# A change to a kernel

A Trainium2 kernel in raw Bass. Each change is traced through the code before it is run; then its result is given, and at the end why.

## The inputs

From the reference program:

~~~python
D_MODEL = 1024
BATCH = 1
SEQ = 256
DEPTH = 2
HEAD_DIM = 64
N_SB = 6
N_DSA = 6
N_IDX = 8
IDX_DIM = 64
TOPK_MAX = 256
N_HG = 4
HG_DK = 128
HG_DV = 64
D_FF = 4 * D_MODEL
ROPE_THETA = 500000.0
ROT_DIM = HEAD_DIM // 4
Q_BLOCK = 128
HG_CHUNK = 64
EPS = 1e-6
F_MIN = 1e-12
NEG = -1e30
W_SB = N_SB * HEAD_DIM
W_DSA = N_DSA * HEAD_DIM
W_HF = N_HG * HG_DK
W_HV = N_HG * HG_DV
IDX_SCALE = (IDX_DIM * N_IDX) ** -0.5
SPLITS = (W_SB, W_SB, W_SB,
          W_DSA, HEAD_DIM, HEAD_DIM,
          N_IDX * IDX_DIM, IDX_DIM, N_IDX,
          W_HF, W_HF, W_HV, W_HV,
          D_MODEL, D_MODEL, D_MODEL)
D_IN = sum(SPLITS)
DEPTH_2 = 1
MEM_LEN = 256
GRID_W = 64
NA_HEADS = D_MODEL // (2 * HEAD_DIM)
NA_WIN_ROWS = 8
NA_WIN_COLS = 16
DIL_PAIRS = ((128, 1), (512, 4), (2048, 16))
DIL_GROUPS = len(DIL_PAIRS)
DIL_HEADS_PER_GROUP = D_MODEL // (4 * HEAD_DIM)
DIL_HEADS = DIL_GROUPS * DIL_HEADS_PER_GROUP
DIL_BLOCK = 128
MEM_HEADS = 4
T5_BUCKETS = 32
T5_MAX_DIST = 1024
def setup_inputs(seed=0):
    out = dict(first_inputs(seed))
    for name, value in second_inputs(seed + 1).items():
        if name != "x":
            out[name + "_2"] = value
    return out
def setup_inputs(seed=0):
    import zlib
    import numpy as np
    out = dict(_drawn_inputs(seed))
    spreads = {}
    factors = {'norm_mix': 3.234,
     'qn_dsa': 5.829,
     'kn_dsa': 6.961,
     'hgrn_lb': 3.562,
     'hgrn_onorm': 4.469,
     'g_mix_2': 8.0,
     'qk_gain_2': 4.251,
     't5_table_2': 4.041,
     'g_mem_2': 8.0,
     'b_r1_2': 64.0,
     'b_r2_2': 34.768,
     'na_rpb_2': 4.558,
     'g_ffn_2': 8.0}
    for name, (base, spread) in spreads.items():
        noise = np.random.default_rng([zlib.crc32(name.encode()), seed]).standard_normal(out[name].shape)
        drawn = base * np.exp(spread * noise) if base else spread * noise
        out[name] = jnp.asarray(drawn.astype(out[name].dtype))
    for name, factor in factors.items():
        out[name] = (out[name] * factor).astype(out[name].dtype)
    return out
~~~

## The kernel

This version passes the check below. Parts that the changes do not touch are left out, as marked.

~~~python
import math
from contextlib import ExitStack
import numpy as np
import concourse.bass as bass
from concourse import mybir
F32 = mybir.dt.float32
U32 = mybir.dt.uint32
ALU = mybir.AluOpType
ACT = mybir.ActivationFunctionType
AX = mybir.AxisListType
P = 128
T = 256
NT = T // P
D = 1024
KD = D // P
# ... lines 16 to 20 left out
N_SB, N_DSA, N_IDX, N_HG, HG_DV, HG_CHUNK = 6, 6, 8, 4, 64, 64
# ... lines 22 to 59 left out
FM = {n: (n, w - 1) for n, _, w in PROJ[-4:]}
# ... lines 61 to 78 left out
        for kind, v in (("dl", u), ("dn", u - 1), ("dt", u - 2), ("dp", u - 3)):
# ... lines 80 to 84 left out
def block2_steps():
# ... lines 86 to 92 left out
    def w(n, i, *ks):
        return [("w", n, i, k) for k in ks]
# ... lines 95 to 104 left out
    fill = {6: w(0, 0, 4), 7: w(0, 1, 4), 8: w(0, 0, 5), 9: w(0, 1, 5)}
    for k in range(4):
        fill[10 + 2 * k], fill[11 + 2 * k] = w(0, 0, k), w(0, 1, k)
    for u in range(6, 19):
# ... lines 109 to 115 stand in the diff
PRODUCTS = ("m1", "m4", "m5", "m2", "m7", "m3", "m6")
ADDS = {"m1": ((0, 0, 1), (1, 1, 1)), "m4": ((0, 0, 1), (1, 0, 1)), "m5": ((0, 0, -1), (0, 1, 1)),
        "m2": ((1, 0, 1), (1, 1, -1)), "m7": ((0, 0, 1),), "m3": ((0, 1, 1), (1, 1, 1)), "m6": ((1, 1, 1),)}
DOWN_THERE = (("m7", "m2"), ("m3", "m6"))
# ... lines 120 to 153 left out
    at = 0
# ... lines 155 to 171 left out
class Banks:
# ... lines 173 to 175 left out
        self.turn, self.long_turn, self.ring = 0, 0, RING
        self.at = {}
# ... lines 178 to 185 left out
    def give_at(self, key, b, told=True):
        assert key not in self.at, key
        self.at[key] = (b, self.uses[b], self.fulls[b] if told else None)
        self.uses[b] += 1
        self.fulls[b] += told
    def bank(self, key):
        return self.at[key][0]
    def full(self, key):
        b, _, f = self.at[key]
        return self.full_sem[b], f + 1
    def freed(self, key):
        b, u, _ = self.at[key]
        return self.free_sem[b], u + 1
    def before(self, key):
        b, u, _ = self.at[key]
        return self.free_sem[b], u
def build(nc, a, out):
    ctx = ExitStack()
    with ctx:
        ctx.enter_context(nc.allow_non_contiguous_dma(reason="parameter columns of a few KiB"))
        def sb(name, shape, dt=F32):
            return ctx.enter_context(nc.sbuf_tensor(name, shape, dt))
        def sem(name):
            return ctx.enter_context(nc.semaphore(name))
# ... lines 210 to 245 left out
        ident = c_(P)
# ... lines 247 to 251 left out
        wr = c_(KD, 36)
# ... lines 253 to 325 left out
        M.at = REGION - 4096
# ... lines 327 to 387 left out
        wslot += [Cutter(region, at_live, slot_at(j)).cut(KD, 512) for j in range(SLOTS, HALVES)]
# ... lines 389 to 392 left out
        S = Cutter(region, at_six + 4096 + P, at_six)
# ... lines 394 to 399 left out
        psum = [ctx.enter_context(nc.psum_tensor(f"bank{b}", [P, 512], F32)) for b in range(8)]
        NA_ROW = NA_HEADS * 15 * 31
        kv_dram = nc.dram_tensor("mem_kv_rows", [P, NT * 512], F32, kind="Internal").ap()
        na_dram = nc.dram_tensor("na_bias_rows", [GRID, NA_ROW], F32, kind="Internal").ap()
        t5_row_dram = nc.dram_tensor("t5_rows", [12, 512], F32, kind="Internal").ap()
        t5_dram = nc.dram_tensor("t5_bias_rows", [12, P, 512], F32, kind="Internal").ap()
        gate_dram = nc.dram_tensor("gate_rows", [N_EXP, T], F32, kind="Internal").ap()
        bank_full = [sem(f"bank{b}_full") for b in range(8)]
        bank_free = [sem(f"bank{b}_free") for b in range(8)]
        slot_full = [sem(f"slot{j}_full") for j in range(MSLOTS)]
        (x_late_loaded, first_half_loaded, down_chunk_used, consts_loaded, x_loaded, first_loaded, eps_set, act_step, dve_step, ss_ready, ffn_squared, ffn_summed,
         rs_ready, diag_ready, log1p_ready, exp_z_ready, sp_ready, sba_ready, head_sums, head_std, R_ready, sig_ready, f_ready,
         logf_ready, level_exponents, level_exps, level_ready, o_sums, o_std, og_ready, rel_used, rowmax_ready,
         exps_ready, probs_ready, probsT_used, gates_ready, mix_ready, hid_ready, lb_shifted, lb_exps,
# ... lines 414 to 420 stand in the diff
             "logf_ready level_exponents level_exps level_ready o_sums o_std og_ready rel_used rowmax_ready "
             "exps_ready probs_ready probsT_used gates_ready mix_ready hid_ready lb_shifted lb_exps "
             "mem_loaded kv_stored kv_loaded dense_turned dense_hT t5_loaded t5_masked t5_stored t5_copied bias_loaded seg_squared seg_sums seg_std seg_normed "
# ... lines 424 to 430 stand in the diff
        NCH = len(chunks)
        chunk_at = {c[0]: n for n, c in enumerate(chunks)}
        arrive, slot_total = [], [0] * MSLOTS
        for n, c in enumerate(chunks):
# ... lines 435 to 445 left out
        bk = Banks(bank_full, bank_free)
# ... lines 447 to 449 left out
        def give_turns(l, name, half):
            for j in (2 * half, 2 * half + 1):
                bk.give((l, name, j))
        def seven_chunk(c):
            return c if c in FM else ("g", c)
        for l in range(DEPTH):
            if l == 0:
                give_turns(l, "hT", 0)
# ... lines 458 to 581 left out
        for st in B2:
# ... lines 583 to 594 left out
            elif st[0] == "dl":
                if st[1] == DIL_UNITS:
                    bk.ring = 4
                    bk.turn = bk.bank((2, "p", P_ORDER[-1], 1)) + 1
# ... lines 599 to 606 left out
            elif st[0] == "w" and st[3] == WO_FIRST:
                _, n, i, _ = st
                if n == 0:
                    bk.give_at((2, "wo", 0, i), 4 + i)
                else:
                    bk.give((2, "wo", 1, i))
            elif st[0] == "th":
                bk.ring = RING
                give_turns(2, "h2T", 0)
        for n in range(2):
# ... lines 617 to 623 stand in the diff
        for pair in range(4):
            bk.give_at((2, "xg", 0, pair), FIRST_GATHERS[pair])
        for r in range(4):
            bk.give_at((2, "y", r), 4 + r)
        exp_last, n_used = [], 0
        for q in range(QUADS):
            for j in range(2):
                bk.give_at((2, "up", q, j), 2 + j)
# ... lines 632 to 638 left out
                if j == 0:
                    bk.give_at((2, "put", q), 0)
            if q + 1 < QUADS:
                for n in range(2):
                    bk.give_at((2, "xg", q + 1, n), n)
            bk.give_at((2, "turn", q), 2)
            for n in range(2):
                bk.give_at((2, "eo", q, n), 3 - n)
# ... lines 647 to 665 left out
        norms = [(x, x_there[0], (0, "hT"), g_mix[:, 0, :], hR, junk_mix),
# ... lines 667 to 672 left out
        N_MIX, N_MEM, N_MLP, N_P, N_FFN = (0, 3), 1, (2, 4), 5, 6
# ... lines 674 to 728 left out
        def load_chunk(queue, m):
# ... lines 730 to 732 left out
            if j != HALVES:
                flat = wslot[j].rearrange("p k n -> p (k n)")
                dst = flat.rearrange("p (e f) -> p e f", e=4)
            g, piece = c // 4, c % 4
            if by_expert(q, g):
# ... lines 738 to 741 left out
                src = rows.rearrange("p (e f) -> p e f", e=4)
            elif g < 2 and q == 0:
                w = a[("w1_2", "w3_2")[g]][0, es].rearrange("e (c k p) n -> p c e k n", p=P, c=4)
                dst = dst.rearrange("p e (k n) -> p e k n", k=2)
                for e in range(4):
                    queue.dma_start(dst[:, e], w[:, piece, e]).then_inc(exp_arrive[m][0], 16)
                return
            elif g < 2:
                w = a[("w1_2", "w3_2")[g]][0, es].rearrange("e (p c k) n -> p e c (k n)", p=P, c=4)
                src = w[:, :, piece, :]
            else:
                src = a["w2_2"][0, es].rearrange("e (p k) n -> p e k n", p=P)[:, :, piece, :]
            if m == QUADS * QCH - 1:
                for n, loaded in ((0, exp_arrive[m][0]), (1, last_half_loaded)):
                    cs = slice(512 * n, 512 * n + 512)
                    for h in range(2):
                        queue.dma_start(two_halves[h][:, :, cs], src[:, 2 * h:2 * h + 2, cs]).then_inc(loaded, 16)
                return
            if j != HALVES:
                queue.dma_start(dst, src).then_inc(exp_arrive[m][0], 16)
            else:
                for h in range(2):
                    if h and m < MSLOTS:
                        queue.wait_ge(*bk.full((2, "router", NT - 1)))
                    queue.dma_start(two_halves[h], src[:, 2 * h:2 * h + 2, :]).then_inc(exp_arrive[m][0], 16)
        def load_expert(queue, q, ex):
            src = a[("w1_2", "w3_2", "w2_2")[q % 3]][0, bass.ds(ex, 1), :, :].rearrange("e (k p) n -> p (e k) n", p=P)
            dst = wslot[q]
            if q % 3 == 2:
                dst = dst.rearrange("p k n -> p (k n)").rearrange("p (k n) -> p k n", k=4)
            queue.dma_start(dst, src).then_inc(slot_full[q], 16)
        def load_expert_chunks(queue):
            for m in range(QUADS * QCH):
# ... lines 775 to 787 left out
                else:
                    queue.wait_ge(*bk.freed((2, "pair", KD - 1)))
# ... lines 790 to 792 left out
        def _(sp):
# ... lines 794 to 804 left out
            for n, (key, l, name, r0, kt, c0, w) in enumerate(chunks):
# ... lines 806 to 814 left out
                if name == "w_br":
                    k = 0
                    for part, kk in (("w_br_sb", 3), ("w_br_dsa", 3), ("w_br_hgrn", 2)):
                        src = a[part][l, :, c0:c0 + w].rearrange("(k p) n -> p k n", p=P)
                        sp.dma_start(s[:, k:k + kk, 0:w], src).then_inc(arrive[n][0], 16)
# ... lines 820 to 827 left out
                else:
                    src = a[name][l, r0:r0 + kt * P, c0:c0 + w].rearrange("(k p) n -> p k n", p=P)
                    sp.dma_start(s[:, 0:kt, 0:w], src).then_inc(arrive[n][0], 16)
# ... lines 831 to 851 left out
        def _(pool):
# ... lines 853 to 873 left out
            for r in range(2):
                for h in range(NA_HEADS):
                    src = bass.AP(tensor=na_dram.tensor, offset=(h * rows + 5 - r) * cols + 15,
                                  ap=[[NA_ROW - 1, GRID], [cols, 6], [1, GRID]])
                    pool.dma_start(na_bias[64 * r:64 * r + 64, h, :, :], src).then_inc(bias_loaded, 16)
            for h in range(12):
                src = bass.AP(tensor=t5_dram.tensor, offset=h * P * 512 + 127, ap=[[511, P], [1, 384]])
                pool.dma_start(dil_bias[:, h, :], src).then_inc(bias_loaded, 16)
# ... lines 882 to 886 left out
        def _(pe):
            mm, turn = nc.tensor.matmul, nc.tensor.transpose
            def bank_of(key):
                if bk.at[key][1]:
                    pe.wait_ge(*bk.before(key))
                return psum[bk.bank(key)]
            def full(ins, key):
                ins.then_inc(bank_full[bk.bank(key)], 1)
# ... lines 895 to 905 left out
            def turn_half(n, half):
                src, there, (l, name), _, _, _ = norms[n]
                for w in there[half]:
                    pe.wait_ge(*w)
                for j in (2 * half, 2 * half + 1):
                    b = bank_of((l, name, j))
                    for k in (2 * j, 2 * j + 1):
                        for i in range(NT):
                            c = T * (k % 2) + P * i
                            t = turn(b[:, c:c + P], src[:, i, k * P:(k + 1) * P], ident)
                    full(t, (l, name, j))
            def turned(n, half):
                l, name = norms[n][2]
                wait_freed([(l, name, j) for j in (2 * half, 2 * half + 1)])
# ... lines 920 to 925 left out
            def token_major(key, w, act, i, halves=(0, 1)):
                b, cols = bank_of(key) if 0 in halves else psum[bk.bank(key)], w.shape[2]
                for k in range(4 * halves[0], 4 * halves[-1] + 4):
                    t = mm(b[:, 0:cols], act(k)[:, i * P:(i + 1) * P], w[:, k, :],
                           start=(k == 0), stop=(k == KD - 1))
                if 1 in halves:
                    full(t, key)
# ... lines 933 to 944 left out
            def h_tile(k):
                return hT[:, k, :]
# ... lines 947 to 1009 left out
            def p_product(c, m):
# ... lines 1011 to 1019 left out
                if n == 2 and c == P_SEVENS[0]:
                    pe.wait_ge(p_row_sums, 1)
                if 2 <= n < 6:
                    pe.wait_ge(p_quarter_sums, 4 * P_SEVENS.index(c) + n - 1)
# ... lines 1024 to 1031 left out
            def wo_product(l, n, m):
# ... lines 1033 to 1038 left out
                if n == 0 and m == "m2":
                    pe.wait_ge(mix_ready, KD * l + 8)
                weight, row = {"m5": (1, 1), "m6": (2, 2), "m7": (3, 3), "m3": (4, 0), "m4": (0, 4)}.get(m, (0, 0))
                if weight:
                    pe.wait_ge(wo_quarter_sums, 8 * l + 4 * n + weight)
                if n == 0 and row:
                    pe.wait_ge(wo_row_sums, 4 * l + row)
# ... lines 1046 to 1078 left out
            for l in range(DEPTH):
# ... lines 1080 to 1104 left out
                for s in MIX:
# ... lines 1106 to 1196 left out
                    elif kind == "hj":
                        pe.wait_ge(rows_copied, 2 * l + 2)
                        full(mm(bank_of(key)[:, 0:T], turned_ident, hv[:, 1, :], start=True, stop=True), key)
                    elif kind == "ho":
                        pe.wait_ge(rows_copied, 2 * l + 2)
# ... lines 1202 to 1234 left out
                pe.wait_ge(mix_ready, KD * l + 4)
# ... lines 1236 to 1258 left out
                pe.wait_ge(up_sums_ready, 8 * l + 1)
                pe.wait_ge(h_sums_ready, 4 * l + 1)
# ... lines 1261 to 1268 left out
                pe.wait_ge(h_sums_ready, 4 * l + 4)
# ... lines 1270 to 1272 left out
                for c in range(1, 8):
                    arrived((l, ("up", c)))
                    pe.wait_ge(up_sums_ready, 8 * l + c + 1)
# ... lines 1276 to 1280 left out
                for c4 in range(8):
                    arrived((l, ("down", c4)))
                    pe.wait_ge(*hid_done(l, 17 + 2 * c4))
                    pe.wait_ge(sums_ready, 8 * l + c4 + 1)
# ... lines 1285 to 1289 left out
                    for m in PRODUCTS:
                        key, (left, right) = (l, "down", m), factors[m]
                        b = bank_of(key) if c4 == 0 else psum[bk.bank(key)]
                        if c4 == 7 and m == PRODUCTS[-1]:
                            turn_half(N_P if l == DEPTH - 1 else N_MIX[l + 1], 0)
                        for t2 in range(2):
                            t = mm(b[:, :], left[:, t2, :], right[:, t2, :],
                                   start=(c4 == 0 and t2 == 0), stop=(c4 == 7 and t2 == 1))
                        if c4 == 7:
                            full(t, key)
# ... lines 1300 to 1305 stand in the diff
                    _, c, i, half = st
                    w = arrived((2, ("p", c))) if i == 0 and half == 0 else slot(chunk_at[(2, ("p", c))])
                    token_major((2, "p", c, i), w, h_tile, i, (half,))
                elif kind == "ps":
                    p_product(st[1], st[2])
                elif kind == "pt":
# ... lines 1312 to 1316 left out
                    for j in range(2):
                        buf, col = tiles2[2 * c2 + j]
                        for i in range(NT):
                            t = turn(b[:, T * j + i * P:T * j + (i + 1) * P], buf[:, i, col:col + P], ident)
                    full(t, (2, "pt", c2))
                elif kind in ("dl", "dt", "dp"):
                    if st == ("dl", 0):
                        wait_freed([(2, "pt", c2) for c2 in range(4, 10)])
                    elif st == ("dp", 0):
                        pe.wait_ge(p_rows_copied, 3)
# ... lines 1327 to 1334 left out
                elif kind == "w":
# ... lines 1336 to 1339 left out
                    b = bank_of(key) if k == WO_FIRST else psum[bk.bank(key)]
                    if n == 0 and i == 0:
                        wait_freed([(2, "pair", PAIR_ORDER.index(k))])
                    t = mm(b[:, :], oT2(k)[:, i * P:(i + 1) * P], slot(chunk_at[(2, ("wo", n))])[:, k, :],
                           start=(k == WO_FIRST), stop=(k == WO_LAST))
                    if k == WO_LAST:
# ... lines 1346 to 1369 stand in the diff
            mm(b[:, 32:64], ones, chosen[:, 0, :], start=True, stop=False)
            t = mm(b[:, 32:64], before, chosen[:, 1, :], start=False, stop=True)
            full(t, (2, "rank"))
            b = bank_of((2, "count"))
            mm(b[:, 0:32], ones, chosen[:, 0, :], start=True, stop=False)
            full(mm(b[:, 0:32], ones, chosen[:, 1, :], start=False, stop=True), (2, "count"))
            spin(7, 256)
            pe.wait_ge(h_rows_ready, 2)
            x_rows = x[:, :, :].rearrange("p i (m k) -> p i k m", k=KD)
            def turn_tables():
                pe.wait_ge(gates_made, 1)
                b = bank_of((2, "gateT"))
                for i in range(NT):
                    t = turn(b[0:N_EXP, i * P:(i + 1) * P], fine[2][:, i, :], ident)
                full(t, (2, "gateT"))
            def turn_puts(q):
                pe.wait_ge(put0_ready, q + 1)
                b = bank_of((2, "put", q))
                for i in range(NT):
                    t = turn(b[:, P * i:P * i + P], pick[:, i, :], ident)
# ... lines 1390 to 1437 left out
            for q in range(QUADS):
# ... lines 1439 to 1473 left out
                wait_freed([(2, "turn", q)])
                for c in range(4):
# ... lines 1476 to 1484 left out
                    for n in range(2):
                        if n and c == 3 and q == QUADS - 1:
                            pe.wait_ge(last_half_loaded, 32)
# ... lines 1488 to 1541 left out
        def _(act):
# ... lines 1543 to 1548 left out
            def read(key):
                act.wait_ge(*bk.full(key))
                return psum[bk.bank(key)]
            def free(ins, key):
                ins.then_inc(bank_free[bk.bank(key)], 1)
            def norm(n):
# ... lines 1555 to 1568 left out
                else:
                    link(t)
                    A_(sd[:, n, :], ss[:, n, :], ACT.Sqrt, bias=eps_c, scale=1.0 / D).then_inc(ss_ready, 1)
            def seg_square(j):
                buf, col, nh, g, sc, c = segments[j]
                w = nh * HD
                for i in range(NT):
# ... lines 1576 to 1578 left out
                    for cc in range(col // 512, (col + w - 1) // 512 + 1):
                        if cc in P_SEVENS:
                            act.wait_ge(p_rows_copied, P_SEVENS.index(cc) + 1)
# ... lines 1582 to 1585 left out
                src = buf[:, :, col:col + w]
                dst = (squares if j else mem_squares)[:, 0:NT * w].rearrange("p (i f) -> p i f", i=NT)
                A_(dst, src, ACT.Square).then_inc(seg_squared, 1)
            def seg_sqrt(j):
                nh = segments[j][2]
                act.wait_ge(seg_sums, j + 1)
                A_(seg_sd[:, :, 0:nh], seg_ss[:, :, 0:nh], ACT.Sqrt, bias=eps_c, scale=1.0 / HD).then_inc(seg_std, 1)
# ... lines 1593 to 1616 left out
            def row_m1(l, c):
                A_(row_corners[:, 6, :], read((l, "ty0", c))[:, 0:256], ACT.Copy).then_inc(row_m1_copied, 1)
# ... lines 1619 to 1621 left out
            for l in range(DEPTH):
# ... lines 1623 to 1631 left out
                A_(sd14, ss14, ACT.Sqrt, bias=eps_c, scale=1.0 / HD).then_inc(head_std, 1)
# ... lines 1633 to 1635 left out
                t.then_inc(rows_copied, 1)
# ... lines 1637 to 1645 left out
                t.then_inc(rows_copied, 1)
                for i in range(NT):
                    A_(hsg[i], four[:, 1, i, :], ACT.Sigmoid, scale=r_[i]).then_inc(sig_ready, 1)
# ... lines 1649 to 1658 left out
                for s in MIX:
# ... lines 1660 to 1664 left out
                    elif kind == "gc":
                        A_(gate_corners[s[2]][:, 6, :], read((l, "gy") + s[1:])[:, 0:P], ACT.Copy).then_inc(seven_m1_copied, 1)
                    elif kind == "gf":
                        c, t2 = s[1:]
                        act.wait_ge(*bk.freed((l, "gy", c, t2)))
                        dst = fT if c in FM else gT[:, 4 * c:4 * c + 4, :]
# ... lines 1671 to 1678 left out
                    elif kind == "hq":
                        m = s[1]
                        if m < 2:
                            act.wait_ge(row_corners_used, l + 1)
# ... lines 1683 to 1689 left out
                    elif kind == "rt" and s[1] % 2 == 0:
                        if s[1] == 0:
                            act.wait_ge(row_corners_used, l + 1)
                        free(A_(RT[:, s[1], :], read(key)[:, 0:T], ACT.Copy), key)
                    elif kind == "z":
# ... lines 1695 to 1698 left out
                        A_(two, two, ACT.Exp, scale=-1.0).then_inc(exp_z_ready, 1)
# ... lines 1700 to 1731 left out
                    elif kind == "on":
                        act.wait_ge(o_sums, l + 1)
                        A_(sd8, ss8, ACT.Sqrt, bias=eps_c, scale=1.0 / HD).then_inc(o_std, 1)
# ... lines 1735 to 1738 left out
                for n in range(2):
                    if n:
                        act.wait_ge(wo_added, 2 * l + 1)
                    A_(row_corners[:, 6, :], read((l, "ty0", "wo", n))[:, 0:256], ACT.Copy).then_inc(wo_m1_copied, 1)
                norm(N_MLP[l])
                tiles = hid.rearrange("p (c f t) n -> p c t f n", f=2, t=2)
                for n in range(16):
                    c, t2 = n // 2, n % 2
                    A_(corners[t2][:, 6, :], read((l, "uy", c, t2))[:, 0:P], ACT.Copy).then_inc(m1_copied, 1)
# ... lines 1748 to 1758 left out
            for st in B2:
                if st[0] == "p" and st[3] == 1 and P_ORDER.index(st[1]) % 2 == 0:
                    projected(st[1], st[2])
                elif st[0] == "pk":
                    c = st[1]
                    A_(p_corners[:, 6, :], read((2, "ty0", c))[:, 0:256], ACT.Copy).then_inc(p_m1_copied, 1)
                    act.wait_ge(*bk.freed((2, "ty1", c)))
                    four = p_corners[:, 0:4, :].rearrange("p (f i) n -> p f i n", f=2)
                    for i in range(NT):
                        t = A_(PP[:, i, 512 * c:512 * c + 512].rearrange("p (f n) -> p f n", f=2), four[:, :, i, :],
                               ACT.Copy, scale=rs[:, N_P, i:i + 1])
                    t.then_inc(p_rows_copied, 1)
# ... lines 1771 to 1775 left out
                elif st[0] == "pt" and st[1] % 2 == 0:
                    c2 = st[1]
                    if c2 == 8:
                        act.wait_ge(p_rows_copied, len(P_SEVENS))
                    src = read((2, "pt", c2))[:, :].rearrange("p (j t) -> p j t", j=2)
                    free(A_(PT[c2], src, ACT.Copy, scale=qkg[:, PT_GAIN[c2]:PT_GAIN[c2] + 1]), (2, "pt", c2))
                elif st[0] in ("dl", "dt", "dp"):
                    attention(att2, st[0], st[1])
            src, there, _, gain, dst, _ = norms[N_FFN]
            def ffn_rows(j):
# ... lines 1786 to 1804 stand in the diff
            A_(grp[1], grp[1], ACT.Exp)
            A_(one[4], one[4], ACT.Exp).then_inc(router_exps, 1)
            for q in range(QUADS):
                A_(quad_hid, read((2, "up", q, 0))[:, :], ACT.Sigmoid).then_inc(experts_up, 1)
                key = (2, "put", q)
                free(A_(put, read(key)[:, 0:T], ACT.Copy), key)
                key = (2, "turn", q)
                free(A_(aTq, read(key)[:, :].rearrange("p (k s) -> p k s", k=4), ACT.Copy), key)
                key = (2, "eo", q, 0)
                free(A_(yslot[:, 0:512], read(key)[:, :], ACT.Copy), key)
            act.wait_ge(overflow_known, 1)
            more = act.value_load(overflow[0:1, 0:1], min_val=0, max_val=1)
            with act.If(more > 0):
                for j in range(4):
                    act.wait_ge(dense_turned, j + 1)
                    for k in (2 * j, 2 * j + 1):
                        t = A_(hT[:, k, :], psum[j][:, T * (k % 2):T * (k % 2) + T], ACT.Copy, scale=g_ffn2[:, k:k + 1])
                    t.then_inc(dense_hT, 1)
                with act.Fori(0, ROUNDS) as it:
                    for e in range(2):
                        for m in range(4):
# ... lines 1826 to 1830 left out
                            A_(sgm[m % 2], psum[m][:, 0:T], ACT.Sigmoid).then_inc(sig2_ready, 1)
        @block.vector
        def _(dve):
# ... lines 1834 to 1839 left out
            def read(key):
                dve.wait_ge(*bk.full(key))
                return psum[bk.bank(key)]
            def free(ins, key):
                ins.then_inc(bank_free[bk.bank(key)], 1)
            def own(key):
                dve.wait_ge(*bk.freed(key))
            def bc(ap, dims):
                return ap.broadcast_to([P] + dims)
# ... lines 1849 to 1877 left out
            def seg_sum(j):
# ... lines 1879 to 1881 left out
                src = (squares if j else mem_squares)[:, 0:NT * w].rearrange("p (i h d) -> p i h d", i=NT, h=nh)
                V.tensor_reduce(seg_ss[:, :, 0:nh], src, AX.X, ALU.add).then_inc(seg_sums, 1)
# ... lines 1884 to 1893 left out
            def attention(at, kind, u):
# ... lines 1895 to 1897 left out
                if kind == "dl":
# ... lines 1899 to 1903 left out
                    if len(parts) == 1:
                        for hh in range(2):
                            key = (at.tag, "dl", u, 0, hh)
                            free(V.tensor_tensor_reduce(out=p[:, w * hh:w * hh + w], in0=read(key)[:, 0:w], in1=bias[hh][0],
                                                        scale=-1.0, scalar=3.0e38, op0=ALU.add, op1=ALU.min,
# ... lines 1909 to 1948 left out
            def up_weight_sums(l, c):
# ... lines 1950 to 1955 left out
                V.tensor_tensor(s4, a12, s2, ALU.subtract).then_inc(up_sums_ready, 1)
            def up_row_sums(l, half):
# ... lines 1958 to 1961 left out
                if half == 0:
                    V.tensor_tensor(t1, b12, b11, ALU.subtract).then_inc(h_sums_ready, 1)
                else:
                    dve.wait_ge(h_sums_ready, 4 * l + 1)
                    V.tensor_tensor(t2, b22, t1, ALU.subtract).then_inc(h_sums_ready, 1)
                    V.tensor_tensor(t3, b22, b12, ALU.subtract).then_inc(h_sums_ready, 1)
                    dve.wait_ge(h_sums_ready, 4 * l + 2)
                    V.tensor_tensor(t4, t2, b21, ALU.subtract).then_inc(h_sums_ready, 1)
            def up_corners(l, c, t2):
# ... lines 1971 to 1976 left out
                dve.wait_ge(m1_copied, 16 * l + 2 * c + t2 + 1)
# ... lines 1978 to 1984 left out
            def quarter_sums_of_rows(l, c):
# ... lines 1986 to 1990 left out
                V.tensor_tensor(s1, a21, a22, ALU.add).then_inc(row_quarter_sums, 1)
                dve.wait_ge(row_quarter_sums, n + 1)
                V.tensor_tensor(s2, s1, a11, ALU.subtract).then_inc(row_quarter_sums, 1)
                V.tensor_tensor(s3, a11, a21, ALU.subtract).then_inc(row_quarter_sums, 1)
                dve.wait_ge(row_quarter_sums, n + 2)
                V.tensor_tensor(s4, a12, s2, ALU.subtract).then_inc(row_quarter_sums, 1)
            def raw_sums(l):
# ... lines 1998 to 2002 left out
                V.tensor_tensor(r4, r2, b21, ALU.subtract).then_inc(raw_row_sums, 1)
            def row_corner_sums(l, c):
                if c == "hh":
                    dve.wait_ge(rows_copied, 2 * l + 1)
                dve.wait_ge(row_m1_copied, 2 * l + 1 + ROW_SEVENS.index(c))
# ... lines 2008 to 2018 left out
            def p_row_quarter_sums():
# ... lines 2020 to 2026 left out
                V.tensor_tensor(r4, r2, b21, ALU.subtract).then_inc(p_row_sums, 1)
            def p_weight_sums(c):
# ... lines 2029 to 2032 left out
                V.tensor_tensor(s1, a21, a22, ALU.add).then_inc(p_quarter_sums, 1)
                dve.wait_ge(p_quarter_sums, n + 1)
                V.tensor_tensor(s2, s1, a11, ALU.subtract).then_inc(p_quarter_sums, 1)
                V.tensor_tensor(s3, a11, a21, ALU.subtract).then_inc(p_quarter_sums, 1)
                dve.wait_ge(p_quarter_sums, n + 2)
                V.tensor_tensor(s4, a12, s2, ALU.subtract).then_inc(p_quarter_sums, 1)
            def p_corner_sums(c):
                n = P_SEVENS.index(c)
                dve.wait_ge(p_m1_copied, n + 1)
                if n:
                    dve.wait_ge(p_rows_copied, n)
# ... lines 2044 to 2054 left out
            def wo_sums(l, m):
                (b11, b12), (b21, b22) = mix_quarters()
                r1, r2, r3, r4 = [wo_row_sums_at[:, j] for j in range(4)]
                if m in (1, 2, 4, 5):
# ... lines 2059 to 2062 left out
                    if m == 2:
                        dve.wait_ge(wo_quarter_sums, 8 * l + 1)
                    elif m == 5:
                        dve.wait_ge(wo_quarter_sums, 8 * l + 2)
                    out_, left, right, op = {1: (s1, a21, a22, ALU.add), 2: (s2, s1, a11, ALU.subtract),
                                             4: (s3, a11, a21, ALU.subtract), 5: (s4, a12, s2, ALU.subtract)}[m]
                    V.tensor_tensor(out_, left, right, op).then_inc(wo_quarter_sums, 1)
                elif m == 3:
                    dve.wait_ge(mix_ready, KD * l + 4)
                    V.tensor_tensor(r1, b12, b11, ALU.subtract).then_inc(wo_row_sums, 1)
                elif m == 7:
                    dve.wait_ge(mix_ready, KD * l + 8)
                    dve.wait_ge(wo_row_sums, 4 * l + 1)
                    V.tensor_tensor(r2, b22, r1, ALU.subtract).then_inc(wo_row_sums, 1)
                    V.tensor_tensor(r3, b22, b12, ALU.subtract).then_inc(wo_row_sums, 1)
                    dve.wait_ge(wo_row_sums, 4 * l + 2)
                    V.tensor_tensor(r4, r2, b21, ALU.subtract).then_inc(wo_row_sums, 1)
            def second_wo_sums(l):
# ... lines 2081 to 2083 left out
                V.tensor_tensor(s1, a21, a22, ALU.add).then_inc(wo_quarter_sums, 1)
                dve.wait_ge(wo_quarter_sums, 8 * l + 5)
                V.tensor_tensor(s2, s1, a11, ALU.subtract).then_inc(wo_quarter_sums, 1)
                V.tensor_tensor(s3, a11, a21, ALU.subtract).then_inc(wo_quarter_sums, 1)
                dve.wait_ge(wo_quarter_sums, 8 * l + 6)
                V.tensor_tensor(s4, a12, s2, ALU.subtract).then_inc(wo_quarter_sums, 1)
            def wo_corner_sums(l, n):
                dve.wait_ge(wo_m1_copied, 2 * l + n + 1)
# ... lines 2092 to 2175 left out
            for l in range(DEPTH):
# ... lines 2177 to 2197 left out
                dve.wait_ge(rows_copied, 2 * l + 1)
# ... lines 2199 to 2223 left out
                t.then_inc(row_corners_used, 1)
# ... lines 2225 to 2228 left out
                for s in MIX:
# ... lines 2230 to 2241 left out
                    elif kind == "ln":
                        for c in range(3):
# ... lines 2244 to 2251 left out
                            V.tensor_tensor(two, two, bc(sbmask.unsqueeze(1), [2, 384]), ALU.mult).then_inc(sp_ready, 1)
# ... lines 2253 to 2349 left out
                    elif kind == "hl":
# ... lines 2351 to 2360 left out
                        src = read(key)[:, :].rearrange("p (h i m c) -> p h i m c", h=N_HG, i=NT, c=half)
                        for i in range(NT):
                            dst = attT[:, :, i, :].rearrange("p h (m s c) -> p h m s c", s=2, c=half)[:, :, :, 1, :]
# ... lines 2364 to 2408 left out
                V.tensor_scalar(neg_rs, rs[:, N_MLP[l], :], -1.0, None, ALU.mult).then_inc(neg_rs_ready, 1)
# ... lines 2410 to 2418 left out
                dve.wait_ge(neg_rs_ready, l + 1)
# ... lines 2420 to 2431 left out
            for st in B2:
# ... lines 2433 to 2443 left out
                elif st[0] == "nb":
                    nb = na_bias.rearrange("p h m c -> p (h m) c")
                    link(V.tensor_tensor(nb, nb, bc(nawin.unsqueeze(1), [6 * NA_HEADS, GRID]), ALU.add))
                elif st[0] == "pt" and st[1] % 2 == 1:
                    c2 = st[1]
                    if c2 == 9:
                        dve.wait_ge(p_rows_copied, len(P_SEVENS))
                    src = read((2, "pt", c2))[:, :].rearrange("p (j t) -> p j t", j=2)
                    free(V.tensor_scalar(PT[c2], src, qkg[:, PT_GAIN[c2]:PT_GAIN[c2] + 1], None, ALU.mult), (2, "pt", c2))
# ... lines 2453 to 2458 left out
            for n in range(2):
                for i in range(NT):
                    xs = x[:, i, 512 * n:512 * n + 512]
                    free(V.tensor_tensor(xs, read((2, "wo", n, i))[:, :], xs, ALU.add), (2, "wo", n, i))
                    if n and not i:
                        _, _, _, gain, dst, _ = norms[N_FFN]
                        b = read((2, "h2T", 1))
# ... lines 2466 to 2477 stand in the diff
            for i in range(NT):
                free(V.scalar_tensor_tensor(out=rl[:, i, :], in0=read((2, "router", i))[:, 0:36],
                                            scalar=rs[:, N_FFN, i:i + 1], in1=rbias, op0=ALU.mult, op1=ALU.add),
                     (2, "router", i))
            own((2, "router", 0))
            own((2, "router", 1))
            gl, fl = rl[:, :, 0:N_GRP], rl[:, :, N_GRP:36]
            gd, fd = bc(desc[:, N_EXP - N_GRP:].unsqueeze(1), [NT, N_GRP]), bc(desc.unsqueeze(1), [NT, N_EXP])
# ... lines 2486 to 2492 left out
            for i in range(NT):
                t = V.scalar_tensor_tensor(out=fine[2][:, i, :].rearrange("p (g e) -> p g e", g=N_GRP),
                                           in0=bc(grp[0][:, i, :].unsqueeze(2), [N_GRP, EPG]), scalar=NEG,
# ... lines 2496 to 2591 left out
            with dve.If(more > 0):
# ... lines 2593 to 2609 left out
                for q in range(4):
                    i, n = q // 2, q % 2
                    V.tensor_copy(x_out[:, i, 512 * n:512 * n + 512], psum[4 + q][:, :]).then_inc(dense_rows, 1)
def host_parameters(v):
# ... lines 2614 to 2618 left out
    wr = np.concatenate([v["w_r1_2"][0], v["w_r2_2"][0]], axis=1)
# ... lines 2620 to 2679 left out
~~~

## The check

Each version is built for the chip and then run in the instruction-level simulator with its race detector on. The run must end, and the outputs must be finite and agree with the reference within bounds. A version can fail by a data race, a semaphore race, a deadlock, NaN or inf, wrong values, a read of memory that it has not written, or a refusal by the build. The simulator fills memory that was never written with NaN and refuses most reads of bytes that still belong to an earlier tile.

## Change 1, to the kernel above

~~~diff
--- before.py
+++ after.py
@@ -109,7 +109,7 @@
         four = unit(u)
         s += four[:1] + fill.get(u, []) + four[1:]
     s += w(0, 0, 6) + w(0, 1, 6) + w(1, 0, 4, 5, 0, 1) + w(0, 0, 7) + w(0, 1, 7) + w(1, 0, 2, 3, 6, 7)
-    return s + [("th",)] + w(1, 1, 4, 5, 0, 1, 2, 3, 6, 7)
+    return s + [("th",)] + w(1, 1, 4, 5, 0, 1) + [("t0",)] + w(1, 1, 2, 3) + [("r0",)] + w(1, 1, 6, 7)
 B2 = block2_steps()
 WO_FIRST, WO_LAST = 4, 7
 FIRST_GATHERS = (0, 1, 4, 5)
@@ -414,7 +414,7 @@
          mem_loaded, kv_stored, kv_loaded, dense_turned, dense_hT, t5_loaded, t5_masked, t5_stored, t5_copied, bias_loaded, seg_squared, seg_sums, seg_std, seg_normed,
          router_shifted, router_exps, gates_made, gateT_ready, gate_stored, aT_ready, sig2_ready,
          dense_rows, out_stored, na_stored, zeros_set, picks_made, pick_ready, put0_ready, h_rows_ready, overflow_known, experts_up, dense_step, expert_chunk_used, sums_done,
-         sums_ready, neg_rs_ready, up_sums_ready, h_sums_ready, m1_copied, last_half_loaded, row_quarter_sums, raw_row_sums, row_m1_copied, rows_copied, row_corners_used, wo_quarter_sums, wo_row_sums, wo_m1_copied, wo_added, p_quarter_sums, p_row_sums, p_m1_copied, p_rows_copied,
+         sums_ready, neg_rs_ready, up_sums_ready, h_sums_ready, m1_copied, last_half_loaded, row_quarter_sums, raw_row_sums, row_m1_copied, rows_copied, row_corners_used, wo_quarter_sums, wo_row_sums, wo_m1_copied, wo_added, p_quarter_sums, p_row_sums, p_m1_copied, p_rows_copied, first_tile_turned, first_tile_copied,
          quarter_sums_ready, row_sums_ready, seven_m1_copied, seven_sigmoids) = [sem(n) for n in (
              "x_late_loaded first_half_loaded down_chunk_used consts_loaded x_loaded first_loaded eps_set act_step dve_step ss_ready ffn_squared ffn_summed "
              "rs_ready diag_ready log1p_ready exp_z_ready sp_ready sba_ready head_sums head_std R_ready sig_ready f_ready "
@@ -424,7 +424,7 @@
              "router_shifted router_exps gates_made gateT_ready gate_stored aT_ready sig2_ready "
              "dense_rows out_stored na_stored zeros_set "
              "picks_made pick_ready put0_ready h_rows_ready overflow_known experts_up dense_step expert_chunk_used sums_done "
-             "sums_ready neg_rs_ready up_sums_ready h_sums_ready m1_copied last_half_loaded row_quarter_sums raw_row_sums row_m1_copied rows_copied row_corners_used wo_quarter_sums wo_row_sums wo_m1_copied wo_added p_quarter_sums p_row_sums p_m1_copied p_rows_copied "
+             "sums_ready neg_rs_ready up_sums_ready h_sums_ready m1_copied last_half_loaded row_quarter_sums raw_row_sums row_m1_copied rows_copied row_corners_used wo_quarter_sums wo_row_sums wo_m1_copied wo_added p_quarter_sums p_row_sums p_m1_copied p_rows_copied first_tile_turned first_tile_copied "
              "quarter_sums_ready row_sums_ready seven_m1_copied seven_sigmoids").split()]
         gate_row = [sem(f"gate_row{j}") for j in range(2)]
         chunks = chunks_of_layer(0) + chunks_of_layer(1) + chunks_of_block2()
@@ -617,7 +617,8 @@
             used((2, ("wo", n)), (2, "wo", n, 1))
         for i in range(NT):
             bk.give((2, "router", i))
-        give_turns(2, "h2T", 1)
+        for j in (2, 3):
+            bk.give_at((2, "h2T", j), 4 + j)
         bk.give((2, "rank"))
         bk.give_at((2, "count"), 6)
         bk.give_at((2, "gateT"), 7)
@@ -1300,6 +1301,18 @@
                     if c4 < 7:
                         t.then_inc(down_chunk_used, 1)
             first_rows(N_P, [(2, "p", P_ORDER[0], i) for i in range(NT)], arrived((2, ("p", P_ORDER[0]))), h_tile)
+            def turn_tile(i):
+                src, there = norms[N_FFN][:2]
+                pe.wait_ge(*there[1][i])
+                for j in (2, 3):
+                    b = psum[bk.bank((2, "h2T", j))] if i else bank_of((2, "h2T", j))
+                    for k in (2 * j, 2 * j + 1):
+                        c = T * (k % 2) + P * i
+                        t = turn(b[:, c:c + P], src[:, i, k * P:(k + 1) * P], ident)
+                    if i:
+                        full(t, (2, "h2T", j))
+                    else:
+                        t.then_inc(first_tile_turned, 1)
             for st in B2:
                 kind = st[0]
                 if kind == "p":
@@ -1346,24 +1359,27 @@
                         full(t, key)
                 elif kind == "th":
                     turn_half(N_FFN, 0)
-            turned(N_FFN, 0)
+                elif kind == "t0":
+                    turn_tile(0)
+                elif kind == "r0":
+                    turned(N_FFN, 0)
+                    token_major((2, "router", 0), wr, h_tile, 0, (0,))
             def spin(b, cols):
                 mm(psum[b][:, 0:cols], ident, oT2_rows[:, 0:cols], start=True, stop=True)
             oT2_rows = PP[:, 0, 0:512]
-            token_major((2, "router", 0), wr, h_tile, 0, (0,))
-            turn_half(N_FFN, 1)
             token_major((2, "router", 1), wr, h_tile, 1, (0,))
+            pe.wait_ge(first_tile_copied, 2)
+            turn_tile(1)
+            token_major((2, "router", 0), wr, h_tile, 0, (1,))
+            b = psum[bk.bank((2, "router", 1))]
             for j in (2, 3):
                 wait_freed([(2, "h2T", j)])
-                for i in range(NT):
-                    for k in (2 * j, 2 * j + 1):
-                        t = mm(psum[bk.bank((2, "router", i))][:, 0:36], h_tile(k)[:, i * P:(i + 1) * P], wr[:, k, :],
-                               start=False, stop=(k == KD - 1))
-                    if j == 3:
-                        full(t, (2, "router", i))
+                for k in (2 * j, 2 * j + 1):
+                    t = mm(b[:, 0:36], h_tile(k)[:, P:2 * P], wr[:, k, :], start=False, stop=(k == KD - 1))
+            full(t, (2, "router", 1))
             before, ones = sbmask[:, 0:P], sbmask[:, P:2 * P]
-            spin(7, 512)
-            spin(7, 512)
+            for _ in range(3):
+                spin(7, 512)
             pe.wait_ge(picks_made, 1)
             b, chosen = bank_of((2, "rank")), fine[4]
             mm(b[:, 0:32], before, chosen[:, 0, :], start=True, stop=True)
@@ -1786,19 +1802,28 @@
                 b = read((2, "h2T", j))
                 A_(dst[:, 2 * j, :], b[:, 0:T], ACT.Copy, scale=gain[:, 2 * j:2 * j + 1])
                 free(A_(dst[:, 2 * j + 1, :], b[:, T:2 * T], ACT.Copy, scale=gain[:, 2 * j + 1:2 * j + 2]), (2, "h2T", j))
+            def ffn_tile(i):
+                b = read((2, "h2T", 2)) if i else psum[bk.bank((2, "h2T", 2))]
+                for k in (4, 5):
+                    at = T * (k % 2) + P * i
+                    t = A_(dst[:, k, P * i:P * i + P], b[:, at:at + P], ACT.Copy, scale=gain[:, k:k + 1])
+                return t
             for half in range(2):
                 for i in range(NT):
                     if half and i:
                         ffn_rows(0)
                         A_(sd[:, N_FFN, 0:1], eps_c, ACT.Sqrt)
+                        act.wait_ge(first_tile_turned, 1)
+                        ffn_tile(0).then_inc(first_tile_copied, 1)
                     act.wait_ge(*there[half][i])
                     cs = slice(512 * half, 512 * half + 512)
                     A_(ffn_squares[:, i, cs], src[:, i, cs], ACT.Square, accum_out=ss_ffn[:, i, half:half + 1]
                        ).then_inc(ffn_squared, 1)
-            ffn_rows(3)
+            free(ffn_tile(1), (2, "h2T", 2))
             act.wait_ge(ffn_summed, 1)
             A_(sd[:, N_FFN, :], ss[:, N_FFN, :], ACT.Sqrt, bias=eps_c, scale=1.0 / D).then_inc(ss_ready, 1)
             act.wait_ge(rs_ready, N_FFN + 1)
+            act.wait_ge(*bk.full((2, "h2T", 3)))
             for i in range(NT):
                 A_(x[:, i, :], x[:, i, :], ACT.Copy, scale=rs[:, N_FFN, i:i + 1]).then_inc(h_rows_ready, 1)
             act.wait_ge(router_shifted, 1)
@@ -2466,12 +2491,18 @@
                         V.tensor_scalar(dst[:, 2, :], b[:, 0:T], gain[:, 2:3], None, ALU.mult)
                         free(V.tensor_scalar(dst[:, 3, :], b[:, T:2 * T], gain[:, 3:4], None, ALU.mult), (2, "h2T", 1))
                         V.memset(best, 3.0e38)
+                        dve.wait_ge(first_tile_turned, 2)
+                        b = psum[bk.bank((2, "h2T", 3))]
+                        for k in (6, 7):
+                            t = V.tensor_scalar(dst[:, k, 0:P], b[:, T * (k % 2):T * (k % 2) + P], gain[:, k:k + 1], None, ALU.mult)
+                        t.then_inc(first_tile_copied, 1)
             _, _, _, gain, dst, _ = norms[N_FFN]
-            b = read((2, "h2T", 2))
-            free(V.tensor_tensor(dst[:, 4:6, :], b[:, :].rearrange("p (k t) -> p k t", k=2),
-                                 bc(gain[:, 4:6].unsqueeze(2), [2, T]), ALU.mult), (2, "h2T", 2))
             dve.wait_ge(ffn_squared, 2 * NT)
             V.tensor_reduce(ss[:, N_FFN, :], ss_ffn, AX.X, ALU.add).then_inc(ffn_summed, 1)
+            b = read((2, "h2T", 3))
+            for k in (6, 7):
+                t = V.tensor_scalar(dst[:, k, P:T], b[:, T * (k % 2) + P:T * (k % 2) + T], gain[:, k:k + 1], None, ALU.mult)
+            free(t, (2, "h2T", 3))
             dve.wait_ge(ss_ready, N_FFN + 1)
             V.reciprocal(rs[:, N_FFN, :], sd[:, N_FFN, :]).then_inc(rs_ready, 1)
             dve.wait_ge(rs_ready, N_FFN + 1)
~~~

### Trace

1. The hunks, in order.
 - `block2_steps`: `("t0",)` goes after `w(1,1,4,5,0,1)` and `("r0",)` after `w(1,1,2,3)`.
 - Two semaphores, `first_tile_turned` and `first_tile_copied`, are added to both name lists.
 - Banks: `(2,"h2T",2)` and `(2,"h2T",3)` move to banks 6 and 7; `rank` takes an earlier ring turn.
 - TensorE: `turn_tile(i)`, the `t0` and `r0` branches, a reordered router, and three spins on bank 7.
 - ScalarE: `ffn_tile` copies k=4,5 per tile; a wait on full `(2,"h2T",3)` precedes the scaling of `x`.
 - VectorE: k=6,7 are copied per tile; the whole-bank k=4,5 multiply goes.

2. Names. Both lists insert the two names after `p_rows_copied`, in the same order and before `quarter_sums_ready`, so the unpacking still lines up. The total against the 256 semaphores on the core, of which some are reserved, cannot be formed from the printed lines; the growth is two.

3. `first_tile_turned`. For `turn_tile(0)`, j=2 gives value 1 and j=3 gives value 2, both from TensorE. The Trainium skill's TensorE page says matmuls start and complete in program order, and a transpose is one. Hence 1 means bank 6 is done and 2 means bank 7 is done. ScalarE waits for 1 and reads bank 6; VectorE waits for 2 and reads bank 7. No other increment can meet either wait.

4. `first_tile_copied`. ScalarE adds 1 on its k=5 copy and VectorE adds 1 on its k=7 copy. TensorE waits for 2, the full total, so either arrival order is fine. Each increment rides the second of two instructions on a FIFO queue, behind the k=4 and k=6 copies.

5. Bank collision. Can TensorE write bank 6 or 7 while tile 0 is being read? `turn_tile(1)` stands after `pe.wait_ge(first_tile_copied, 2)`. While ScalarE reads bank 6 after value 1, TensorE writes bank 7, a different bank. After tile 1, `full` fires once per bank, and the readers use `read((2,"h2T",2))` and `read((2,"h2T",3))`. The two engines never share a bank here.

6. Columns. For j=2, k=4, i=0, c=0; k=5 gives c=256. For i=1, c=128 and 384. `ffn_tile` uses `at = T*(k%2)+P*i`, the same numbers, and writes `dst[:,k,P*i:P*i+P]`. VectorE reads 0 and 256 for tile 0, then 128 and 384 for tile 1. All four 128-column pieces per bank are written before being read. Transposes overwrite; a later transpose in the bank clears at most bits, not data, so tile 0 would survive anyway.

7. Do banks 6 and 7 wait properly on their previous user? `turn_tile(0)` calls `bank_of`, which waits on `before(key)`. Tile 1 skips it, already owning the bank. `count` at 6 and `gateT` at 7 are given later, so they wait for the h2T frees through the same counters.

8. Could a router share bank 6 or 7? It is given before h2T 2 and 3, so `bank_of` at `t0` would then wait for a router not yet written: a hang. The bodies of `give` and the value of `RING` are left out. `th` and `wo(1,1)` take turns before the routers. The passing code's `spin(7,512)` follows directly on `full` of router 1, while VectorE still has to read it, so bank 7 was no router bank. With a ring of four, taking bank a for `wo(1,0)`, the order is h2T 0 and 1 at a+1 and a+2, `wo(1,1)` at a+3, and routers at a and a+1, all below 4. Nothing printed puts a router at 6.

9. Cycle hunt at `t0`. TensorE waits `there[1][0]`, which by its use per half and tile is the add of `wo(1,0)`. That product ended before `th`, since `w(1,0,2,3,6,7)` holds k=7. VectorE frees it, scales h2T 1 and frees that, and only then waits for `first_tile_turned` 2. ScalarE runs `ffn_rows(0)`, freeing h2T 0, before its wait. Neither holds `t0` back.

10. Cycle hunt at `r0`. `turned(N_FFN,0)` needs h2T 0 and 1 freed, both independent of what follows. Router 0 starts in its own bank, and `wo(1,1)` then ends with k=6,7. VectorE, past its tile-0 copies, adds `wo(1,1)`. TensorE next starts router 1, whose ring predecessor is long finished, waits for 2 copies, and transposes tile 1 after `there[1][1]`. ScalarE's last square needs the same add and comes before `ffn_tile(1)`. VectorE's reduce waits on 4 squares, which do not need tile 1's transpose. The chain runs forward.

11. Router sums. Router 0 gets k=0..3 with start at k=0, then k=4..7 with `halves=(1,)`, reading columns 0:128 covered by the wait for 2. `full` follows. Router 1 starts in a separate bank, so its start clears nothing of router 0. Its k=4..7 follow `wait_freed` on h2T 2 and then 3, incremented by ScalarE's and VectorE's last tile-1 copies. Stop falls at k=7, then `full`. `wr` has 36 columns, matching `b[:,0:36]`.

12. In-place scaling of `x`. Formerly `ffn_rows(3)` ordered ScalarE behind the transposes of k=6,7; that read is removed. The new `act.wait_ge(*bk.full((2,"h2T",3)))` stands directly before `A_(x[:, i, :], ...)`. Bank 7 fills after bank 6 on TensorE, so all transpose reads of `x` are closed.

13. Early overwrite of `dst` k=4..7. Is an older reader open? `h_tile` reads `hT` for block 2's projections, issued on TensorE before `t0`, so value 1 follows their completion. What else shares those bytes stands in left-out lines; the remaining printed output-product operands are `oT2` and a weight slot.

14. Spins. All three come after the wait for h2T 3 freed, and `gateT` on bank 7 comes later on TensorE. `rank` in its new bank goes through `bank_of`. The gated load on router 1's `full` still follows the last router read of `hT`.

15. Operands. A PSUM input with a [P,1] scalar is legal on both engines, outputs are fp32 in SBUF, and `gain` is the one already used.

16. Weighing: no fault is found. The riskiest new access is `turn_tile(1)` writing banks 6 and 7 beside the tile-0 readers, closed by `pe.wait_ge(first_tile_copied, 2)`. The scaling of `x` is next, closed by the wait on full h2T 3. The unseen ring size and the aliasing of `hT` remain as doubt. The forecast is a pass.

Verdict before the run: it passes the check (chance of passing: 85 in 100).

### Result

The version passed the check. It also gave the right result on a Trainium2 chip.

## Why change 1 passed

A near version failed with a data race:

~~~text
PsumBankConflict: PSUM bank conflict (core 0): PE WRITE(bank6) and the earlier Activation READ(bank6) both use PSUM bank 6, partitions 0-31, and nothing orders them: the earlier instruction is Activation instruction #520 and engine PE is only synchronized with Activation instructions through #517.
Prior Instruction I-7576 : ACT Activation out=[dt.float32@hT_set+1280:[[2048, 128], [1, 128]]] in=[dt.float32@bank6_set+256:[[512, 128], [1, 128]], 0, dt.float32@region_set+30685:[[31474, 128], [1, 1]], 0] func=ActivationFunctionType.Copy  update:S[first_tile_copied]++1
[cut]
~~~

From that version to this one:

~~~diff
--- before.py
+++ after.py
@@ -1369,6 +1369,6 @@
             oT2_rows = PP[:, 0, 0:512]
             token_major((2, "router", 1), wr, h_tile, 1, (0,))
+            pe.wait_ge(first_tile_copied, 2)
             turn_tile(1)
-            pe.wait_ge(first_tile_copied, 2)
             token_major((2, "router", 0), wr, h_tile, 0, (1,))
             b = psum[bk.bank((2, "router", 1))]
~~~

The place most easily broken is bank 6 at the second tile. `turn_tile(1)` takes `psum[bk.bank((2, "h2T", j))]` with no `bank_of` wait, so TensorE writes columns 128 and 384 of a bank from which ScalarE's `ffn_tile(0)` may still be reading columns 0 and 256. Disjoint columns do not help: the Trainium skill's PSUM page says two engines on one bank and quadrant collide whatever the address.

The line that keeps it right is `pe.wait_ge(first_tile_copied, 2)` directly before `turn_tile(1)`. ScalarE's k=5 copy and VectorE's k=7 copy give one increment each, so 2 means both banks have been read.

The near version has the same wait one line later, after `turn_tile(1)`. Its message names PE WRITE(bank6) against ScalarE instruction #520, I-7576, which reads `bank6_set+256` and carries `update:S[first_tile_copied]++1`: the k=5 copy of tile 0. TensorE was synchronized only through #517. The message does not name bank 7 against VectorE, and by the printed order that pair is held even without this wait: `turn_tile(1)` first waits for `there[1][1]`, which by its use is VectorE's add of `wo(1,1)`, and VectorE's tile-0 copies out of bank 7 stand before that add. The rule comes from the message and the PSUM page, which agree. This version also gave the right result on a chip; no chip run of the near version is shown.

The trace in hindsight. Steps 4 and 5 decided it: the count of 2 and its place before `turn_tile(1)`; step 16 named that access as the riskiest. Step 8 says "The passing code's `spin(7,512)` follows directly on `full` of router 1": `before, ones = sbmask...` and no instruction stands between, so the order is right, but its placing of the routers rests on an assumed ring of four, while the printed `th` branch sets `bk.ring = RING` before the h2T turns are given, with the value of `RING` and `give` left out. That placing is therefore a guess. Step 13 also rested on left-out aliasing of `hT`. The pass settles both doubts for the simulator: no hang over a router bank and no race on `dst`.

To carry over. When a change splits the filling of one PSUM bank into two parts with reads by another engine in between, check that the writer waits for those reads before its second part, even where the columns are disjoint.
